# A change to a kernel

A Trainium2 kernel in raw Bass. Each change is traced through the code before it is run; then its result is given, and at the end why.

## The inputs

From the reference program:

~~~python
D_MODEL = 2048
BATCH = 1
SEQ = 256
DEPTH = 1
DEC_BATCH = 1
DEC_SEQ = 32
PAST_LEN = 128
CHUNK = 64
N_META = 16
D_RNN = 2560
N_RNN_BLOCKS = 16
RNN_BLOCK = D_RNN // N_RNN_BLOCKS
CONV_W = 4
LRU_C = 8.0
N_HEADS_M = 8
DV_M = D_MODEL // N_HEADS_M
DQK_M = DV_M // 2
HQK = N_HEADS_M * DQK_M
HV = N_HEADS_M * DV_M
N_GROUPS = 4
EXPERTS_PER_GROUP = 4
N_EXPERTS = N_GROUPS * EXPERTS_PER_GROUP
TOP_K_IN_GROUP = 2
D_EXPERT = 512
IN_SIZES = (D_RNN, D_RNN, HQK, HQK, HV, HV, 2 * N_HEADS_M, D_MODEL, D_MODEL)
N_IN = 2 * D_RNN + 2 * HQK + 2 * HV + 2 * N_HEADS_M + 2 * D_MODEL
EPS = 1e-6
kernel_name = "hawk_mlstm_hmoe_streaming_step"
F32 = jnp.float32
~~~

The reference program's inputs, by name, type and shape:

~~~text
x_prompt: float32 [1, 256, 2048]
x_sample: float32 [1, 32, 2048]
state_rglru_conv: float32 [1, 1, 3, 2560]
state_rglru_h: float32 [1, 1, 2560]
state_mlstm_C: float32 [1, 1, 8, 128, 256]
state_mlstm_n: float32 [1, 1, 8, 128]
state_mlstm_m: float32 [1, 1, 8]
meta_tokens: float32 [16, 2048]
norm1_w: float32 [1, 2048]
w_in: float32 [1, 2048, 15376]
b_gates: float32 [1, 16]
conv_w: float32 [1, 4, 2560]
conv_b: float32 [1, 2560]
rg_a_w: float32 [1, 16, 160, 160]
rg_a_b: float32 [1, 2560]
rg_x_w: float32 [1, 16, 160, 160]
rg_x_b: float32 [1, 2560]
rg_lambda: float32 [1, 2560]
mlstm_norm_w: float32 [1, 2048]
w_proj_rnn: float32 [1, 2560, 2048]
w_proj_mlstm: float32 [1, 2048, 2048]
w_out: float32 [1, 2048, 2048]
norm2_w: float32 [1, 2048]
w_router_group: float32 [1, 2048, 4]
b_router_group: float32 [1, 4]
w_router_expert: float32 [1, 2048, 16]
b_router_expert: float32 [1, 16]
w_exp_gate: float32 [1, 16, 2048, 512]
w_exp_up: float32 [1, 16, 2048, 512]
w_exp_down: float32 [1, 16, 512, 2048]
norm_f_w: float32 [2048]
~~~

## The kernel

This version passes the check below. Parts that the changes do not touch are left out, as marked.

~~~python
def build(nc, A, O):
    import concourse.bass as bass
    from concourse import mybir
    from contextlib import ExitStack
    F32, I32, F32R = mybir.dt.float32, mybir.dt.int32, mybir.dt.float32r
    ACT, ALU, AX = mybir.ActivationFunctionType, mybir.AluOpType, mybir.AxisListType
    P = 128
    NM, DM = A["meta_tokens"].shape
    NP, NS = A["x_prompt"].shape[1], A["x_sample"].shape[1]
    TP = NM + NP
    T = TP + NS
    DR = A["conv_w"].shape[2]
# ... lines 13 to 15 left out
    NG, NE = A["w_router_group"].shape[2], A["w_router_expert"].shape[2]
    EG = NE // NG
    DE = A["w_exp_gate"].shape[3]
    EPS = 1e-6
    KD = DM // P
    KR = DR // P
    KE = DE // P
    TT = [(0, P), (P, P), (2 * P, T - 2 * P)]
    NL = TT[2][1]
    PL = TP - 2 * P
# ... lines 26 to 37 left out
    CAP = P // 2
    NPAIR = NE // 2
    MAXR = -(-T // CAP)
    ROUND_ROWS = NE * CAP
    SLOTS = MAXR * ROUND_ROWS
# ... lines 43 to 49 left out
    xn2_rows = nc.dram_tensor("xn2_rows", (T, DM), F32)
    slot_token = nc.dram_tensor("slot_token", (SLOTS + P, 1), I32)
    slot_out = nc.dram_tensor("slot_out", (SLOTS, DM), F32)
    ctx = ExitStack()
    with ctx:
# ... lines 55 to 60 left out
        def sem(name):
            return ctx.enter_context(nc.semaphore(name))
# ... lines 63 to 73 left out
        before = sb("before", [P, P])
        tri = sb("tri", [P, TP])
        trl = sb("trl", [NL, NL])
# ... lines 77 to 82 left out
        small = sb("small", [P, 24])
# ... lines 84 to 90 left out
        HALF = 3 * DM
        xtok = XGf[:, 0:HALF].rearrange("p (a b) -> p a b", a=3)
        xntok = XGf[:, HALF:2 * HALF].rearrange("p (a b) -> p a b", a=3)
        vstage = HBf[:, 0:3 * P].rearrange("p (a b) -> p a b", a=3)
        junk = HBf[:, 512:512 + DM]
# ... lines 96 to 107 left out
        DW = T + TP - P - NS + NL
# ... lines 109 to 115 left out
        li, lf, bc, gg, wp, ws, t0, t1 = (ml(T)[0:NH] for _ in range(8))
# ... lines 117 to 120 left out
        slot_i = sb("slot_i", [P, 2, 3], I32)
# ... lines 122 to 127 left out
        SC = [(P, 0, TP, 0), (P, TP, TP - P, P), (NL, TP + TP - P, NL, 2 * P)]
# ... lines 129 to 134 left out
        junk2 = HBf[:, 8000:8000 + DM]
        xn2t = HBf[:, KD // 4 * BW:KD // 4 * BW + KD * T].rearrange("p (k t) -> p k t", k=KD)
        rows = HBf[:, 0:DM]
        xs = rounded("xs", "HB", DM, 2 * DM).rearrange("p (k e c) -> p k e c", k=KD, e=2)
        ysb = HBf[:, 3 * DM:5 * DM].rearrange("p (e n) -> p e n", e=2)
# ... lines 140 to 147 left out
        HC = KE * CAP
# ... lines 149 to 153 left out
        add2 = tri[:, 0:CAP]
# ... lines 155 to 169 left out
        y1 = xntok
        y2 = HBf[:, 0:HALF].rearrange("p (a b) -> p a b", a=3)
        nb2, nbf = OGf[:, 0:DM], OGf[:, DM:2 * DM]
        rt_at = [2 * DM]
# ... lines 174 to 185 left out
        w1, w2, slf = rt(1), rt(1), rt(2)
# ... lines 187 to 194 left out
        TOUCH = {(i, j) for (b_, _, _, i, _) in PIECES for j in range(GT)
# ... lines 196 to 228 left out
        rounds_ready = sem("rounds_ready")
# ... lines 230 to 294 left out
        y_out = sem("y_out")
        y_free = sem("y_free")
        x_loaded = sem("x_loaded")
        ss_init = sem("ss_init")
        ss_done = sem("ss_done")
        var_ready = sem("var_ready")
        std_ready = sem("std_ready")
        lam_abs = sem("lam_abs")
        lam_exp = sem("lam_exp")
        gelu_done = sem("gelu_done")
        gated = sem("gated")
        a_ready = sem("a_ready")
        sq_ready = sem("sq_ready")
        sqrt_done = sem("sqrt_done")
        z_abs = sem("z_abs")
        z_exp = sem("z_exp")
        mrow_ready = sem("mrow_ready")
        row_exp = sem("row_exp")
        og_ready = sem("og_ready")
        d_ready = sem("d_ready")
        wi_ready = sem("wi_ready")
        w_ready = sem("w_ready")
        vr_ready = sem("vr_ready")
        sr_ready = sem("sr_ready")
        mg_ready = sem("mg_ready")
        cn_stored = sem("cn_stored")
        nb_loaded = sem("nb_loaded")
        ss2_done = sem("ss2_done")
        var2 = sem("var2")
        std2 = sem("std2")
        cols_e = sem("cols_e")
        exps_e = sem("exps_e")
        silu_done = sem("silu_done")
        fin_ss = sem("fin_ss")
        fin_sq = sem("fin_sq")
        fin_var = sem("fin_var")
        fin_std = sem("fin_std")
# ... lines 332 to 341 stand in the diff
        idx_loaded = sem("idx_loaded")
        y_stored = sem("y_stored")
        pool_steps = sem("pool_steps")
        def wait_apart(eng, reached, counter, value):
            value = eng.to_reg(value)
            eng.wait_ge(reached, 1)
            eng.wait_ge(counter, value)
        class Steps:
            def __init__(self, eng, counter):
                self.eng, self.counter, self.base, self.n = eng, counter, 0, 0
            def step(self, ins, beside=None):
                ins.then_inc(self.counter, 1)
                self.n += 1
                if beside is None:
                    self.eng.wait_ge(self.counter, self.base + self.n)
                else:
                    wait_apart(self.eng, beside, self.counter, self.base + self.n)
            def enter(self, i, per):
                self.start, self.per = self.base + self.n, per
                self.base, self.n = self.start + i * per, 0
            def leave(self, count):
                assert self.n == self.per, (self.n, self.per)
                self.base, self.n = self.start + count * self.per, 0
        block = ctx.enter_context(nc.Block())
        @block.sync
        def _(sp):
            def rows_of(name, k):
                return A[name].rearrange("a (k f) -> (a k) f", k=k)
            r = 0
            for name, k in (("norm1_w", KD), ("norm2_w", KD), ("mlstm_norm_w", KD), ("conv_b", KR),
                            ("rg_a_b", KR), ("rg_x_b", KR), ("rg_lambda", KR)):
                sp.dma_start(vstage[r:r + k, 0, :], rows_of(name, k)).then_inc(vec_loaded, 16)
                r += k
            sp.dma_start(vstage[0:CW * KR, 1, :], A["conv_w"][0].rearrange("w (k f) -> (w k) f", k=KR)).then_inc(vec_loaded, 16)
            sp.dma_start(vstage[CW * KR:VB_ROWS, 1, :], A["state_rglru_h"][0].rearrange("a (k f) -> (a k) f", k=KR)).then_inc(vec_loaded, 16)
            sp.dma_start(vstage[0:VC_ROWS, 2, :], A["state_rglru_conv"][0, 0].rearrange("w (k f) -> (w k) f", k=KR)).then_inc(vec_loaded, 16)
            def load_params():
                sp.dma_start(wgif[:, :, :], w_in[:, :, C_GIF:C_GIF + 2 * NH]).then_inc(par_loaded, 16)
                sp.dma_start(wrt[:, :, 0:NG], A["w_router_group"][0].rearrange("(p k) n -> p k n", p=P)).then_inc(par_loaded, 16)
                sp.dma_start(wrt[:, :, NG:NG + NE], A["w_router_expert"][0].rearrange("(p k) n -> p k n", p=P)).then_inc(par_loaded, 16)
                sp.dma_start(gates8[:, 2:4], A["b_gates"][0].rearrange("(c h) -> h c", h=NH), allow_slow_non_contiguous=True).then_inc(par_loaded, 16)
                sp.dma_start(gates8[:, 0:1], A["state_mlstm_m"][0].rearrange("a h -> h a"), allow_slow_non_contiguous=True).then_inc(par_loaded, 16)
                sp.dma_start(nst[:, 2 * NH:3 * NH], A["state_mlstm_n"][0, 0].rearrange("h k -> k h"), allow_slow_non_contiguous=True).then_inc(par_loaded, 16)
            def chunk(n):
# ... lines 386 to 393 left out
                if n < N_PM:
                    c = C_MG + DM + (n - N_MG) * P
                    return w_in[:, :, c:c + P]
                w, c = (w_pm, n - N_PM) if n < N_OUT else (w_out, n - N_OUT)
                return w[:, :, c * P:(c + 1) * P]
            sp.wait_ge(x_loaded, 16 * 5)
            for n in range(G_MOE):
                if n >= 4:
                    sp.wait_ge(groups_done, n - 3)
                dst = ringf[:, n % 4 * CWORDS:(n % 4 + 1) * CWORDS]
                short = N_PR <= n < N_MG and (n - N_PR) % 5 == 4
                sp.dma_start(dst.rearrange("p (k n) -> p k n", k=KR - KD if short else KD), chunk(n)).then_inc(slot_full[n % 4], 16)
                if n == 3:
                    load_params()
            def expert_unit(e, k):
                if k < 4:
                    w, h = (w_eg if k < 2 else w_eu), KD // 2
                    return w[:, e, (k % 2) * h:(k % 2 + 1) * h, :].rearrange("p e k n -> p (e k) n")
                return w_ed[:, e, (k - 4) * (KE // 2):(k - 3) * (KE // 2), :].rearrange("p e k n -> p (e k) n")
            def unit_view(b, k):
                return ring[:, b, :].rearrange("p (k n) -> p k n", k=(KD // 2 if k < 4 else KE // 2))
            for b in (0, 2, 1, 3):
                sp.wait_ge(groups_done, G_MOE - 2 if b % 2 == 0 else G_MOE)
                if b == 2:
                    sp.wait_ge(t_split, G_MOE - 2)
                sp.dma_start(unit_view(b, b), expert_unit(slice(0, 1), b)).then_inc(slot_full[b], 16)
            sp.wait_ge(rounds_ready, 1)
            n = sp.value_load(nrounds[0:1, 0:1], min_val=1, max_val=MAXR)
            def pair(q, turn):
                for u in range(4, 12):
                    sp.wait_ge(groups_done, turn * 12 + (G_MOE + u - 3))
                    sp.dma_start(unit_view(u % 4, u % 6), expert_unit(bass.ds(q * 2 + u // 6, 1), u % 6)
                                 ).then_inc(slot_full[u % 4], 16)
            with sp.Fori(0, n * NPAIR - 1) as t:
                pair(t % NPAIR, t)
                for b in range(4):
                    sp.wait_ge(groups_done, t * 12 + (G_MOE + 8 + b + 1))
                    sp.dma_start(unit_view(b, b), expert_unit(bass.ds(((t + 1) % NPAIR) * 2, 1), b)).then_inc(slot_full[b], 16)
            pair(NPAIR - 1, n * NPAIR - 1)
            sp.wait_ge(groups_done, n * (NPAIR * 12) + (G_MOE - 12 + 8 + 1))
# ... lines 434 to 439 stand in the diff
                if t >= 4:
                    on_dve, count = EVAC[t - 4]
                    pe.wait_ge(dve_evac if on_dve else act_evac, count)
            def product(n, t, rhs_high, rhs_low, ready=None):
                pe.wait_ge(t_rest, n + 1)
                bank_free(t)
                hi, lo, dst = high[n % 4], low[n % 4], bank[t % 4][:, 0:T]
                for k in range(KD):
                    if ready is not None:
                        pe.wait_ge(ready, k + 1)
                    pe.matmul(dst, hi[:, k, :], rhs_high(k), start=(k == 0), stop=False)
                    pe.matmul(dst, hi[:, k, :], rhs_low(k), start=False, stop=False)
                    last = pe.matmul(dst, lo[:, k, :], rhs_high(k), start=False, stop=(k == KD - 1))
                last.then_inc(groups_done, 1)
            def xh(k):
                return x_high[:, k, :]
            def xl(k):
                return x_low[:, k, :]
            pe.wait_ge(consts_ready, 1)
            pe.wait_ge(vec_loaded, 16 * NVEC)
            for c, n in ((0, P), (1, VB_ROWS), (2, VC_ROWS)):
                last = pe.transpose(bank[4][:, c * P:c * P + n], vstage[0:n, c, :], ident[0:n, 0:n])
            last.then_inc(vec_transposed, 1)
            def turn_x(k):
                for i, (t, n) in enumerate(TT):
                    last = pe.transpose(bank[1 + k % 7][:, t:t + n], xntok[0:n, i, k * P:(k + 1) * P], ident[0:n, 0:n])
                last.then_inc(x_transposed, 1)
            pe.wait_ge(vec_ready, 1)
            pe.wait_ge(xn_ready, 3)
            for k in range(7):
                turn_x(k)
            pe.wait_ge(t_rest, 1)
            for k in range(KD):
                pe.wait_ge(xnt_ready, k + 1)
                pe.matmul(bank[0][:, 0:T], high[0][:, k, :], xh(k), start=(k == 0), stop=False)
                pe.matmul(bank[0][:, 0:T], high[0][:, k, :], xl(k), start=False, stop=False)
# ... lines 476 to 493 left out
            def turn_v(n):
                u = V_SEQ[n]
                pe.wait_ge(vt_ready, u + 1)
                for i, (t, m) in enumerate(TT):
# ... lines 498 to 505 left out
            def numerators(h):
# ... lines 507 to 510 left out
                for b, lt in ((5, None), (6, 0), (7, 1)):
# ... lines 512 to 516 left out
                    pe.matmul(bank[b][:, 2 * P:TP], left(2, NL), dw[0:NL, c:c + PL], start=False, stop=False)
                    pe.matmul(bank[b][:, TP:T], left(2, NL), dw[0:NL, c + PL:c + NL], start=False, stop=False)
# ... lines 519 to 521 left out
            def keys_and_squares(h):
                for i, (t, n) in enumerate(TT):
# ... lines 524 to 530 left out
            def states(h):
                pe.wait_ge(kp_ready, h + 1)
                for c in range(2):
                    dst = bank[6][:, 0:DV] if c == 0 else bank[7][:, 0:1]
                    for i, (t, n) in enumerate(TT):
# ... lines 536 to 538 left out
                    r_ = HB[0:NL, h, HV0 + 2 * DV:HV0 + 3 * DV] if c == 0 else ones[0:NL, 0:1]
                    last = pe.matmul(dst, ks[0:NL, :], r_, start=True, stop=True)
                last.then_inc(pe_cn, 1)
            for n in range(1, N_PR):
# ... lines 543 to 560 left out
                if n == N_GIF + 4:
                    pe.wait_ge(rows_t, 1)
                    for c, row in enumerate((gg, wp, ws)):
                        for i, (t, m) in enumerate(TT):
# ... lines 565 to 613 left out
            for i, (t, n) in enumerate(TT):
# ... lines 615 to 623 left out
            for k in range(KD):
                if k >= 4:
                    pe.wait_ge(xn2t_ready, k - 3)
                for i, (t, n) in enumerate(TT):
# ... lines 628 to 632 left out
            for i, (t, n) in enumerate(TT):
# ... lines 634 to 638 left out
            for i, (t, n) in enumerate(TT):
                for j in range(i + 1):
                    m = TT[j][1]
                    pe.matmul(bank[5][0:n, i * NE:(i + 1) * NE], (before if j == i else ones)[0:m, 0:n],
                              picked[0:m, j, :], start=(j == 0), stop=(j == i))
            for j, (_, m) in enumerate(TT):
# ... lines 645 to 648 left out
            pe.wait_ge(rounds_ready, 1)
            nr = pe.value_load(nrounds[0:1, 0:1], min_val=1, max_val=MAXR)
# ... lines 651 to 658 left out
            with pe.Fori(0, nr * NPAIR) as p:
                for e in range(2):
# ... lines 661 to 677 left out
                    if e == 1:
                        pe.wait_ge(y_out, p * 2 + 2)
                        gather_transpose(p + 2)
                    pe.wait_ge(h_act, p * 2 + (e + 1))
                    for c in range(2):
                        pe.wait_ge(gu_copied, p * 4 + (2 * e + c + 3))
                        for j in range(KE):
                            last = pe.matmul(bank[6][:, (c * KE + j) * CAP:(c * KE + j + 1) * CAP],
# ... lines 686 to 688 left out
                    if e == 0:
                        pe.wait_ge(y_out, p * 2 + 1)
                    else:
                        pe.wait_ge(xgt_ready, p + 2)
                    for u in range(2):
                        ru = 6 * e + 4 + u
                        for c in range(2):
# ... lines 696 to 698 left out
                            hh, hl = hs_high[:, k * CAP:(k + 1) * CAP], hs_low[:, k * CAP:(k + 1) * CAP]
                            for b in range(4):
                                dst = bank[b][0:CAP, 0:DE]
# ... lines 702 to 708 left out
        def _(act):
            own = Steps(act, act_steps)
            def load_x(done):
                split = [(0, NM, P - NM), (P - NM, 0, P), (2 * P - NM, 0, PL)]
                act.dma_start(xtok[0:NM, 0, :], A["meta_tokens"]).then_inc(done, 16)
                for i, (r, p0, n) in enumerate(split):
                    act.dma_start(xtok[p0:p0 + n, i, :], A["x_prompt"][0, r:r + n, :]).then_inc(done, 16)
                act.dma_start(xtok[PL:NL, 2, :], A["x_sample"][0]).then_inc(done, 16)
# ... lines 717 to 719 left out
            for i, (t, n) in enumerate(TT):
                act.activation(junk[0:n], xtok[0:n, i, :], ACT.Square, accum_out=small[0:n, i:i + 1]).then_inc(ss_done, 1)
                act.wait_ge(ss_done, i + 1)
            act.wait_ge(var_ready, 1)
            act.activation(small[:, 3:6], small[:, 3:6], ACT.Sqrt).then_inc(std_ready, 1)
# ... lines 725 to 777 left out
            def gate_roots(g):
                act.wait_ge(sq_ready, g + 1)
                for j in range(GT):
                    last = act.activation(RT[j], RT[j], ACT.Sqrt, scale=-1.0)
# ... lines 782 to 785 left out
            def weights_of(h):
# ... lines 787 to 790 left out
                for i, (rows_, c, n, t) in enumerate(SC):
# ... lines 792 to 798 left out
            def roots_of(h):
                act.wait_ge(vr_ready, h + 1)
                act.activation(rd, rd, ACT.Sqrt).then_inc(sr_ready, 1)
# ... lines 802 to 890 left out
            for i, (t, n) in enumerate(TT):
                act.wait_ge(x2_ready, (i + 1) * (KD // 4))
                act.activation(junk2[0:n], xtok[0:n, i, :], ACT.Square, accum_out=small[0:n, 9 + i:10 + i]).then_inc(ss2_done, 1)
                act.wait_ge(ss2_done, i + 1)
            act.wait_ge(var2, 1)
            act.activation(small[:, 12:15], small[:, 12:15], ACT.Sqrt).then_inc(std2, 1)
# ... lines 897 to 900 left out
            act.wait_ge(rounds_ready, 1)
            act.wait_ge(xn2_stored, 16 * 3)
            nr = act.value_load(nrounds[0:1, 0:1], min_val=1, max_val=MAXR)
            def split_weights(p, ru):
                b = ru % 4
                act.wait_ge(slot_full[b], (p * 3 + (ru // 4 + LOADS_MOE[b] + 1)) * 16)
                for c in range(2):
                    if c == 0:
                        act.wait_ge(halves_used, p * 12 + (ru + 1))
                    else:
                        act.wait_ge(groups_done, p * 12 + (G_MOE + ru - 1))
                    act.activation(w_high[(2 * ru + c) % 4], half(w_raw[b], c), ACT.Copy).then_inc(w_split, 1)
            def split_rows(p1):
                act.wait_ge(rows_t_done, p1)
                for b in range(4):
                    act.activation(xs[:, 4 * b:4 * b + 4, :, 0:CAP],
                                   bank[b][:, :].rearrange("p (k e c) -> p k e c", k=4, e=2), ACT.Copy).then_inc(xs_high, 1)
            def copy_gu(p, e, c):
                act.wait_ge(groups_done, p * 12 + (G_MOE + 6 * e + 2 * c + 2))
                if c == 0:
                    act.wait_ge(gu_summed, p * 2 + (e + 1))
                act.activation(gu[:, c, :].rearrange("p (k q) -> p q k", k=KE),
                               bank[4 + c][:, 0:DE].rearrange("p (q k) -> p q k", k=KE), ACT.Copy).then_inc(gu_copied, 1)
            act.sem_inc(gu_summed, 1)
            split_weights(0, 0)
            split_rows(1)
            with act.Fori(0, nr * NPAIR) as p:
                for e in range(2):
                    for u in range(1, 4):
                        split_weights(p, 6 * e + u)
                    copy_gu(p, e, 0)
                    split_weights(p, 6 * e + 4)
                    copy_gu(p, e, 1)
                    act.wait_ge(gu_summed, p * 2 + (e + 2))
                    act.wait_ge(h_act, p * 2 + (e + 1))
                    act.activation(sg, bank[6][:, 0:HC], ACT.Silu).then_inc(silu_done, 1)
                    if e == 1:
# ... lines 938 to 948 stand in the diff
            step = own.step
            def log1p(e, s, s2, p):
                step(v.tensor_scalar(s, e, 2.0, None, ALU.add))
                step(v.reciprocal(s, s))
                step(v.tensor_tensor(s, s, e, ALU.mult))
                step(v.tensor_tensor(s2, s, s, ALU.mult))
                step(v.tensor_scalar(p, s2, 1.0 / 15, None, ALU.mult))
                for c in (13, 11, 9, 7, 5, 3):
                    step(v.scalar_tensor_tensor(out=p, in0=p, scalar=1.0 / c, in1=s2, op0=ALU.add, op1=ALU.mult))
                step(v.scalar_tensor_tensor(out=p, in0=p, scalar=1.0, in1=s, op0=ALU.add, op1=ALU.mult))
                step(v.tensor_scalar(p, p, 2.0, None, ALU.mult))
            def root_mean(a, b, n_, ready, rooted):
                v.tensor_scalar(small[:, b:b + 3], small[:, a:a + 3], 1.0 / n_, EPS, ALU.mult, ALU.add).then_inc(ready, 1)
                v.wait_ge(rooted, 1)
            v.sem_inc(cn_ready, 1)
            v.memset(small[:, :], 1.0).then_inc(ss_init, 1)
            v.wait_ge(vec_transposed, 1)
            for c, n in ((0, P), (1, VB_ROWS), (2, VC_ROWS)):
                last = v.tensor_copy(vec[:, c * P:c * P + n], bank[4][:, c * P:c * P + n])
            last.then_inc(vec_ready, 1)
            v.wait_ge(vec_ready, 1)
            lam = vec[:, V_LM:V_LM + KR]
            v.scalar_tensor_tensor(out=AB[:, 0, 0:KR], in0=lam, scalar=-1.0, in1=lam, op0=ALU.mult, op1=ALU.max).then_inc(lam_abs, 1)
            v.wait_ge(slot_full[0], 16)
            step(v.tensor_copy(high[0], raw[0]))
            v.tensor_tensor(low[0], raw[0], high[0].bitcast(F32), ALU.subtract).then_inc(t_rest, 1)
            v.wait_ge(ss_done, 3)
            root_mean(0, 3, DM, var_ready, std_ready)
            step(v.reciprocal(small[:, 6:9], small[:, 3:6]))
            for i, (t, n) in enumerate(TT):
                v.tensor_scalar(xntok[0:n, i, :], xtok[0:n, i, :], small[0:n, 6 + i:7 + i], None, ALU.mult).then_inc(xn_ready, 1)
            def rest(n):
                v.wait_ge(t_split, n)
                v.tensor_tensor(low[n % 4], raw[n % 4], high[n % 4].bitcast(F32), ALU.subtract).then_inc(t_rest, 1)
            rest(1)
            for k in range(KD):
# ... lines 985 to 991 left out
            def conv(k):
# ... lines 993 to 997 left out
                step(v.tensor_scalar(tmp, xr[:, 0:CONV], tap(0), vec[:, V_CB + k:V_CB + k + 1], ALU.mult, ALU.add))
                for w in range(1, CW - 1):
                    step(v.scalar_tensor_tensor(out=tmp, in0=xr[:, w:w + CONV], scalar=tap(w), in1=tmp, op0=ALU.mult, op1=ALU.add))
                v.scalar_tensor_tensor(out=xr[:, 0:CONV], in0=xr[:, CW - 1:CW - 1 + CONV], scalar=tap(CW - 1), in1=tmp,
                                       op0=ALU.mult, op1=ALU.add).then_inc(conv_done, 1)
                v.wait_ge(conv_done, k + 1)
            def decays():
# ... lines 1005 to 1007 left out
                step(v.tensor_tensor(CL[:, :], CL[:, :], AB[:, 0, 0:KR], ALU.add))
# ... lines 1009 to 1014 left out
            def gate_norms(g):
                v.wait_ge(a_ready, g + 1)
                for j in range(GT):
                    step(v.tensor_tensor(tmp, AB[:, j, :], AB[:, j, :], ALU.mult))
                    last = v.scalar_tensor_tensor(out=RT[j], in0=tmp, scalar=1.0, in1=RT[j], op0=ALU.add, op1=ALU.mult)
# ... lines 1020 to 1022 left out
            def scans(g):
# ... lines 1024 to 1030 left out
                for j in range(GT):
                    last = v.tensor_tensor_scan(RT[j], AB[:, j, :], XG[:, g * GT + j, 0:CONV], 0.0, ALU.mult, ALU.add)
# ... lines 1033 to 1043 left out
            def rows_a():
                v.wait_ge(gif_done, 1)
                v.wait_ge(par_loaded, 16 * NPAR)
                v.tensor_scalar(li, bank[4][0:NH, 0:T], gates8[:, 2:3], None, ALU.add)
                step(v.tensor_copy(lf, bank[4][32:32 + NH, 0:T]))
                step(v.tensor_scalar(lf, lf, gates8[:, 3:4], None, ALU.add))
                v.scalar_tensor_tensor(out=t0, in0=lf, scalar=-1.0, in1=lf, op0=ALU.mult, op1=ALU.max).then_inc(z_abs, 1)
            def rows_b():
# ... lines 1052 to 1055 left out
                v.tensor_tensor_scan(bc[:, 0:TP], t1[:, 0:TP], lf[:, 0:TP], 0.0, ALU.mult, ALU.add)
                step(v.tensor_tensor_scan(bc[:, TP:T], t1[:, TP:T], lf[:, TP:T], 0.0, ALU.mult, ALU.add))
            def rows_c():
# ... lines 1059 to 1062 left out
                step(v.tensor_tensor(t1, bc, t0, ALU.add))
# ... lines 1064 to 1071 left out
            def tokens_of_gates():
                v.wait_ge(gt_mm, 1)
                for i, (t, n) in enumerate(TT):
# ... lines 1075 to 1077 left out
            def values_in(t):
# ... lines 1079 to 1082 left out
                v.tensor_copy(dst[0:NL, 2, :], bank[t % 4][0:NL, 2 * P:3 * P]).then_inc(dve_evac, 1)
            def state_out(h):
# ... lines 1085 to 1087 left out
                v.scalar_tensor_tensor(out=nst[:, h + NH:h + NH + 1], in0=nst[:, 2 * NH + h:2 * NH + h + 1], scalar=hb16[:, h:h + 1],
                                       in1=bank[7][:, 1:2], op0=ALU.mult, op1=ALU.add)
                v.scalar_tensor_tensor(out=cn[:, DV:2 * DV], in0=c0, scalar=hb16[:, h:h + 1], in1=bank[6][:, DV:2 * DV],
                                       op0=ALU.mult, op1=ALU.add).then_inc(cn_ready, 1)
# ... lines 1092 to 1097 left out
            def decay_weights(h):
                v.wait_ge(pe_scores, h + 1)
                v.tensor_tensor(dw[:, 0:TP], bank[5][:, 0:TP], tri[:, 0:TP], ALU.add)
                v.tensor_tensor(dw[:, TP:2 * TP - P], bank[5][:, P:TP], tri[:, 0:TP - P], ALU.add)
                c = SC[2][1]
                v.tensor_tensor(dw[0:NL, c:c + NL], bank[5][0:NL, 2 * P:T], trl[:, :], ALU.add).then_inc(d_ready, 1)
# ... lines 1104 to 1107 left out
                v.tensor_tensor(dw[0:NL, c:c + NL], dw[0:NL, c:c + NL], bank[4][0:NL, c:c + NL], ALU.mult).then_inc(sw_ready, 1)
            def divide(h):
# ... lines 1110 to 1113 left out
                step(v.reciprocal(rd, rd))
                v.tensor_tensor(hh[:, 0:T], bank[6][:, 0:T], rd, ALU.mult)
                v.tensor_tensor(hh[:, T:2 * T], bank[7][:, 0:T], rd, ALU.mult).then_inc(h_ready, 1)
            def head_out(h):
                v.wait_ge(pe_kt, h + 1)
                for i, (t, n) in enumerate(TT):
                    v.tensor_scalar(kp[0:n, i * DQK:(i + 1) * DQK], bank[4][0:n, i * P:i * P + DQK],
                                    gtok[0:n, i, h + NH:h + NH + 1], None, ALU.mult)
                v.tensor_scalar(ks[0:NL], bank[4][0:NL, 2 * P:2 * P + DQK],
                                gtok[0:NL, 2, h + 2 * NH:h + 2 * NH + 1], None, ALU.mult).then_inc(kp_ready, 1)
                v.wait_ge(pe_ss, h + 1)
                v.wait_ge(h_ready, h + 1)
                v.tensor_scalar(rd, bank[5][:, 0:T], 1.0 / DV, EPS, ALU.mult, ALU.add).then_inc(vr_ready, 1)
                v.wait_ge(sr_ready, h + 1)
                step(v.reciprocal(rd, rd))
# ... lines 1129 to 1226 left out
            def merge(i):
# ... lines 1228 to 1231 left out
                v.tensor_tensor(r_, r_, m, ALU.add).then_inc(dve_evac, 1)
# ... lines 1233 to 1257 left out
            for i, (t, n) in enumerate(TT):
                for q in range(KD // 4):
# ... lines 1260 to 1262 left out
                    v.tensor_tensor(xtok[0:n, i, c], xtok[0:n, i, c], bank[u % 4][0:n, :], ALU.add).then_inc(x2_ready, 1)
            v.wait_ge(ss2_done, 3)
            root_mean(9, 12, DM, var2, std2)
            step(v.reciprocal(small[:, 15:18], small[:, 12:15]))
            v.wait_ge(nb_loaded, 16 * 4)
            for i, (t, n) in enumerate(TT):
                v.scalar_tensor_tensor(out=xntok[0:n, i, :].rearrange("p (k q) -> p q k", k=KD),
                                       in0=xtok[0:n, i, :].rearrange("p (q k) -> p q k", k=KD),
                                       scalar=small[0:n, 15 + i:16 + i],
# ... lines 1272 to 1281 left out
            for i, (t, n) in enumerate(TT):
                v.tensor_tensor(gl[0:n, i, :], bank[4][0:n, i * R:i * R + NG], brt[0:n, 0:NG], ALU.add)
                last = v.tensor_tensor(el[0:n, i, :], bank[4][0:n, i * R + NG:(i + 1) * R], brt[0:n, NG:R], ALU.add)
# ... lines 1285 to 1299 left out
            step(v.tensor_reduce(ein, prod.rearrange("p a (g j) -> p a j g", g=NG), AX.X, ALU.add))
            first_max(ein, ekey, v1, o1)
            step(v.scalar_tensor_tensor(out=e2, in0=o1, scalar=NEG, in1=ein, op0=ALU.mult, op1=ALU.add))
# ... lines 1303 to 1310 left out
            v.tensor_tensor(picked, E1, E2, ALU.add).then_inc(chosen, 1)
            v.wait_ge(exps_e, 1)
            step(v.tensor_reduce(gw, gkey, AX.X, ALU.add))
            step(v.tensor_scalar(w1, ex, 1.0, None, ALU.add))
            step(v.tensor_tensor(w1, w1, gw, ALU.mult))
            step(v.reciprocal(w1, w1))
            step(v.tensor_tensor(w2, ex, w1, ALU.mult))
            v.wait_ge(rank_mm, 1)
            for i, (t, n) in enumerate(TT):
                last = v.tensor_copy(rk[0:n, i, :], bank[5][0:n, i * NE:(i + 1) * NE])
            step(last)
            step(v.tensor_tensor(sl, rk, kc[:, 0:NE].rearrange("p (a j) -> p a j", a=1).broadcast_to([P, 3, NE]), ALU.add))
            for m in range(1, MAXR):
                step(v.tensor_scalar(slt, rk, float(m * CAP), float(ROUND_ROWS - CAP), ALU.is_ge, ALU.mult))
                step(v.tensor_tensor(sl, sl, slt, ALU.add))
            for c, E_ in enumerate((E1, E2)):
                step(v.tensor_tensor(slt, E_, sl, ALU.mult))
                step(v.tensor_reduce(slf[:, :, c:c + 1], slt, AX.X, ALU.add))
            step(v.tensor_copy(slot_i[:, :, :], slf.rearrange("p a c -> p c a")))
            step(v.tensor_reduce(cmx[:, 0:1], bank[6][:, 0:NE], AX.X, ALU.max))
            step(v.memset(cmx[:, 1:2], 1.0))
            for m in range(1, MAXR):
                step(v.scalar_tensor_tensor(out=cmx[:, 1:2], in0=cmx[:, 0:1], scalar=float(m * CAP), in1=cmx[:, 1:2],
                                            op0=ALU.is_gt, op1=ALU.add))
            v.tensor_copy(nrounds[:, :], cmx[:, 1:2]).then_inc(rounds_ready, 1)
            v.sem_inc(h_act, 1)
            v.sem_inc(y_out, 1)
            v.wait_ge(rounds_ready, 1)
            nr = v.value_load(nrounds[0:1, 0:1], min_val=1, max_val=MAXR)
            def rest_of_weights(p, ru):
                for c in range(2):
                    v.wait_ge(w_split, p * 24 + (2 * ru + c + 1))
                    v.tensor_tensor(half(w_low[ru % 4], c), half(w_raw[ru % 4], c),
                                    w_high[(2 * ru + c) % 4].bitcast(F32), ALU.subtract).then_inc(w_rest, 1)
            def rest_of_rows(p):
                for b in range(4):
                    v.wait_ge(xs_high, p * 4 + (b + 1))
                    last = v.tensor_tensor(xs[:, 4 * b:4 * b + 4, :, CAP:2 * CAP],
                                           bank[b][:, :].rearrange("p (k e c) -> p k e c", k=4, e=2),
                                           xs[:, 4 * b:4 * b + 4, :, 0:CAP].bitcast(F32), ALU.subtract)
                last.then_inc(xgt_ready, 1)
            rest_of_weights(0, 0)
            for b in range(4):
                v.wait_ge(xs_high, b + 1)
                last = v.tensor_tensor(xs[:, 4 * b:4 * b + 4, :, CAP:2 * CAP],
                                       bank[b][:, :].rearrange("p (k e c) -> p k e c", k=4, e=2),
                                       xs[:, 4 * b:4 * b + 4, :, 0:CAP].bitcast(F32), ALU.subtract)
            last.then_inc(xgt_ready, 1)
            with v.Fori(0, nr * NPAIR) as p:
                for e in range(2):
                    for u in range(1, 5):
                        rest_of_weights(p, 6 * e + u)
                    v.wait_ge(silu_done, p * 2 + (e + 1))
                    v.tensor_tensor(hf, sg, bank[6][:, HC:2 * HC], ALU.mult).then_inc(h_steps, 1)
                    v.wait_ge(h_steps, p * 4 + (2 * e + 1))
                    v.tensor_copy(hs_high, hf).then_inc(h_steps, 1)
                    v.wait_ge(h_steps, p * 4 + (2 * e + 2))
                    v.tensor_tensor(hs_low, hf, hs_high.bitcast(F32), ALU.subtract).then_inc(h_act, 1)
                    if e == 1:
                        rest_of_rows(p + 1)
                    rest_of_weights(p, 6 * e + 5)
                    rest_of_weights(p, 6 * e + 6)
                    v.wait_ge(groups_done, p * 12 + (G_MOE + 6 * e + 6))
                    if e == 0:
                        v.wait_ge(y_free, p + 1)
# ... lines 1376 to 1393 stand in the diff
            step = own.step
            pool.memset(ones[:, :], 1.0)
            pool.memset(zeros_i[:, :], 0)
            for e in range(NE):
                pool.memset(kc[:, e:e + 1], float(e * CAP))
            for j in range(EG):
                pool.memset(kc[:, NE + j:NE + j + 1], float(EG - j))
            pool.memset(tri[:, :], 0.0)
            pool.memset(trl[:, :], 0.0)
            step(pool.memset(ident[:, :], 0.0))
            pool.affine_select(out=before[:, :], in_=ones[:, :], compare_op=ALU.is_gt, fill=0.0, base=0,
                               pattern=[[1, P]], channel_multiplier=-1)
            pool.affine_select(out=tri[:, :], in_=tri[:, :], compare_op=ALU.is_ge, fill=NEG, base=0,
                               pattern=[[1, TP]], channel_multiplier=-1)
            step(pool.affine_select(out=trl[:, :], in_=trl[:, :], compare_op=ALU.is_ge, fill=NEG, base=0,
                                    pattern=[[1, NL]], channel_multiplier=-1))
            step(pool.memset(trl[0:PL, PL:NL], NEG))
            pool.iota(tokid[:, :], pattern=[[P, 3]], base=0, channel_multiplier=1)
            pool.affine_select(out=ident[:, :], in_=ident[:, :], compare_op=ALU.not_equal, fill=1.0, base=0,
                               pattern=[[-1, P]], channel_multiplier=1).then_inc(consts_ready, 1)
            pool.wait_ge(consts_ready, 1)
            pool.dma_start(slot_token.rearrange("(p c) o -> p (c o)", p=P), zeros_i[:, :]).then_inc(zeroed, 16)
            pool.wait_ge(vec_ready, 1)
            pool.wait_ge(ss_done, 3)
            for m in range(2):
                for i in range(GT):
                    last = pool.memset(bd[m][i], 0.0)
            step(last)
            for g in range(G):
                for m, name in enumerate(("rg_a_w", "rg_x_w")):
                    if g > 0:
                        pool.wait_ge(gate_mm, (2 * g - 1 + m) * GT)
                    for b, r, n, i, p0 in PIECES:
                        c = RB * b - (i - 1) * P
                        pool.dma_start(bd[m][i][p0:p0 + n, c:c + RB], A[name][0, g * BG + b, r:r + n, :]).then_inc(bd_loaded[m], 16)
            C0 = A["state_mlstm_C"][0, 0]
            pool.wait_ge(gt_ready, 1)
            pool.dma_start(O["p_m"][0].rearrange("a h -> h a"), gates8[:, 4:5], allow_slow_non_contiguous=True).then_inc(out_stored, 16)
            pool.dma_start(O["s_m"][0].rearrange("a h -> h a"), gates8[:, 5:6], allow_slow_non_contiguous=True).then_inc(out_stored, 16)
            with pool.Fori(0, NH) as h:
                pool.wait_ge(cn_ready, h + 1)
                pool.dma_start(c0, C0[bass.ds(h, 1), :, :].rearrange("a k v -> (a k) v")).then_inc(c0_loaded, 16)
                wait_apart(pool, gt_ready, cn_ready, h + 2)
                pool.dma_start(O["p_C"][0, 0][bass.ds(h, 1), :, :].rearrange("a k v -> (a k) v"), cn[:, 0:DV]).then_inc(cn_stored, 16)
                pool.dma_start(O["s_C"][0, 0][bass.ds(h, 1), :, :].rearrange("a k v -> (a k) v"), cn[:, DV:2 * DV]).then_inc(cn_stored, 16)
                pool.wait_ge(cn_stored, h * 32 + 32)
            pool.dma_start(O["p_n"][0, 0].rearrange("h k -> k h"), nst[:, 0:NH], allow_slow_non_contiguous=True).then_inc(out_stored, 16)
            pool.dma_start(O["s_n"][0, 0].rearrange("h k -> k h"), nst[:, NH:2 * NH], allow_slow_non_contiguous=True).then_inc(out_stored, 16)
            pool.wait_ge(st_ready, 1)
            for c, s_ in enumerate("ps"):
                pool.dma_start(O[s_ + "_h"][0].rearrange("a (k f) -> (a k) f", k=KR), vec[0:KR, c * P:(c + 1) * P]).then_inc(out_stored, 16)
                pool.dma_start(O[s_ + "_conv"][0, 0].rearrange("w (k f) -> (w k) f", k=KR),
                               vec[KR:CW * KR, c * P:(c + 1) * P]).then_inc(out_stored, 16)
            pool.wait_ge(xn2_ready, 3)
            for i, (t, n) in enumerate(TT):
                pool.dma_start(xn2_rows[t:t + n, :], xntok[0:n, i, :]).then_inc(xn2_stored, 16)
            pool.wait_ge(zeroed, 16)
            pool.wait_ge(rounds_ready, 1)
            pool.tensor_tensor(add2[:, :], ident[:, 0:CAP], ident[:, CAP:P], ALU.add).then_inc(add2_ready, 1)
            for c in range(2):
                for i, (t, n) in enumerate(TT):
                    pool.indirect_dma_start(out=slot_token[:, :], out_offset=bass.IndirectOffsetOnAxis(ap=slot_i[0:n, c, i:i + 1], axis=0),
                                            in_=tokid[0:n, i:i + 1], in_offset=None).then_inc(perm_written, 16)
            pool.wait_ge(perm_written, 16 * 6)
            pool.wait_ge(xn2_stored, 16 * 3)
            nr = pool.value_load(nrounds[0:1, 0:1], min_val=1, max_val=MAXR)
            with pool.If(nr > 1):
                step(pool.memset(HBf[:, 2 * DM:3 * DM], 0.0))
                with pool.Fori(0, (SLOTS - ROUND_ROWS) // P) as k:
                    pool.dma_start(slot_out[bass.ds(k * P + ROUND_ROWS, P), :], HBf[:, 2 * DM:3 * DM]).then_inc(rest_zeroed, 16)
                pool.wait_ge(rest_zeroed, (SLOTS - ROUND_ROWS) // P * 16)
            with pool.Else():
                pool.nop()
            def gather(p, p1):
                pool.dma_start(gidx[:, :], slot_token[bass.ds(p * P, P), :]).then_inc(idx_loaded, 16)
                wait_apart(pool, rounds_ready, idx_loaded, p1 * 16)
                pool.indirect_dma_start(out=rows, out_offset=None, in_=xn2_rows[:, :],
                                        in_offset=bass.IndirectOffsetOnAxis(ap=gidx[:, :], axis=0)).then_inc(rows_gathered, 16)
            pool.sem_inc(y_free, 1)
            gather(0, 1)
            with pool.Fori(0, nr * NPAIR) as p:
# ... lines 1475 to 1503 stand in the diff
    from concourse import mybir
    from concourse.bass_utils import run_bass_kernel_spmd
    nc = bacc.Bacc("TRN2", target_bir_lowering=False, num_devices=1)
    arrays, A, O = {}, {}, {}
    for name, value in inputs.items():
        a = np.ascontiguousarray(value)
        arrays["in_" + name] = a
        A[name] = nc.dram_tensor("in_" + name, a.shape, mybir.dt.from_np(a.dtype), kind="ExternalInput").ap()
    shapes = {"y_p": inputs["x_prompt"].shape, "y_s": inputs["x_sample"].shape}
    for s, b in (("p", inputs["x_prompt"].shape[0]), ("s", inputs["x_sample"].shape[0])):
        for k, name in (("conv", "state_rglru_conv"), ("h", "state_rglru_h"), ("C", "state_mlstm_C"),
                        ("n", "state_mlstm_n"), ("m", "state_mlstm_m")):
            full = inputs[name].shape
            shapes[s + "_" + k] = (full[0], b) + tuple(full[2:])
    for key, shape in shapes.items():
        O[key] = nc.dram_tensor("out_" + key, tuple(shape), mybir.dt.float32, kind="ExternalOutput").ap()
    build(nc, A, O)
    r = run_bass_kernel_spmd(nc, [arrays], core_ids=[0]).results[0]
    return tuple(r["out_" + key] for key in shapes)
~~~

## The check

Each version is built for the chip and then run in the instruction-level simulator with its race detector on. The run must end, and the outputs must be finite and agree with the reference within bounds. A version can fail by a data race, a semaphore race, a deadlock, NaN or inf, wrong values, a read of memory that it has not written, or a refusal by the build. The simulator fills memory that was never written with NaN and refuses most reads of bytes that still belong to an earlier tile. The race detector takes semaphore waits and drains, with what follows from them, as order. Queue order serves between TensorE's matmuls and transposes, except in the row-tile case below; on another engine it does not order a compute instruction's write after an earlier compute instruction's read, whatever the distance. It also counts as data races, when nothing orders them, two engines on one PSUM bank and 32-partition quadrant, reads included; two matmuls from different row tiles of one tiling mode into one bank and quadrant; and two Pool instructions in which different Q7 cores both read or both write the same 16 partitions, the cores being counted from each operand's start partition. A wait on an engine's compute instruction covers its earlier compute instructions. Most reads of SBUF or PSUM bytes last written under another tensor's name are refused, padding included.

## Change 1, to the kernel above

~~~diff
--- before.py
+++ after.py
@@ -332,10 +332,11 @@
         cn_ready = sem("cn_ready")
         vec_ready = sem("vec_ready")
         xr_loaded = sem("xr_loaded")
-        y_loaded = [sem(f"y_loaded{i}") for i in range(3)]
+        y_loaded = [[sem(f"y_loaded{i}_{c}") for c in range(2)] for i in range(3)]
         fin_out = sem("fin_out")
         zeroed = sem("zeroed")
         out_stored = sem("out_stored")
+        rows_out = sem("rows_out")
         xn2_stored = sem("xn2_stored")
         perm_written = sem("perm_written")
         rest_zeroed = sem("rest_zeroed")
@@ -434,6 +435,11 @@
             sp.dma_start(unit_view(0, 0), expert_unit(slice(0, 1), 0)).then_inc(slot_full[0], 16)
             for b in range(4):
                 wait_apart(sp, rounds_ready, slot_full[b], n * (NPAIR * 3 * 16) + (LOADS_MOE[b] + (1 if b == 0 else 0)) * 16)
+            for i, (r, p0, n) in enumerate([(0, NM, P - NM), (P - NM, 0, P), (2 * P - NM, 0, PL)]):
+                sp.wait_ge(fin_out, i + 1)
+                sp.dma_start(O["y_p"][0, r:r + n, :], xtok[p0:p0 + n, i, :]).then_inc(rows_out, 16)
+            sp.dma_start(O["y_s"][0], xtok[PL:NL, 2, :]).then_inc(rows_out, 16)
+            sp.wait_ge(rows_out, 16 * 4)
         @block.tensor
         def _(pe):
             def bank_free(t):
@@ -938,11 +944,12 @@
                         split_rows(p + 2)
                     split_weights(p, 6 * e + 5)
                     split_weights(p, 6 * e + 6)
+            act.activation(small[:, 9:10], small[:, 9:10], ACT.Sqrt)
             for i, (t, n) in enumerate(TT):
                 act.wait_ge(fin_ss, i + 1)
                 act.activation(y1[0:n, i, :], xtok[0:n, i, :], ACT.Square, accum_out=small[0:n, 18 + i:19 + i]).then_inc(fin_sq, 1)
-            act.wait_ge(fin_var, 1)
-            act.activation(small[:, 21:24], small[:, 21:24], ACT.Sqrt).then_inc(fin_std, 1)
+                act.wait_ge(fin_var, i + 1)
+                act.activation(small[:, 21 + i:22 + i], small[:, 21 + i:22 + i], ACT.Sqrt).then_inc(fin_std, 1)
         @block.vector
         def _(v):
             own = Steps(v, dve_steps)
@@ -1376,18 +1383,36 @@
                     for b in range(4):
                         last = v.tensor_copy(ysb[0:CAP, e, b * DE:(b + 1) * DE], bank[b][0:CAP, 0:DE])
                     last.then_inc(y_out, 1)
-            for i, (t, n) in enumerate(TT):
-                v.wait_ge(y_loaded[i], 16 * 2)
-                step(v.scalar_tensor_tensor(out=xtok[0:n, i, :], in0=y1[0:n, i, :], scalar=w1[0:n, i, :],
-                                            in1=xtok[0:n, i, :], op0=ALU.mult, op1=ALU.add))
-                v.scalar_tensor_tensor(out=xtok[0:n, i, :], in0=y2[0:n, i, :], scalar=w2[0:n, i, :],
-                                       in1=xtok[0:n, i, :], op0=ALU.mult, op1=ALU.add).then_inc(fin_ss, 1)
-            v.wait_ge(fin_sq, 3)
-            root_mean(18, 21, DM, fin_var, fin_std)
-            step(v.reciprocal(small[:, 0:3], small[:, 21:24]))
-            for i, (t, n) in enumerate(TT):
+            def take(i, c):
+                t, n = TT[i]
+                v.wait_ge(y_loaded[i][c], 16)
+                if c == 0:
+                    step(v.scalar_tensor_tensor(out=xtok[0:n, i, :], in0=y1[0:n, i, :], scalar=w1[0:n, i, :],
+                                                in1=xtok[0:n, i, :], op0=ALU.mult, op1=ALU.add))
+                else:
+                    v.scalar_tensor_tensor(out=xtok[0:n, i, :], in0=y2[0:n, i, :], scalar=w2[0:n, i, :],
+                                           in1=xtok[0:n, i, :], op0=ALU.mult, op1=ALU.add).then_inc(fin_ss, 1)
+            def mean(i):
+                v.wait_ge(fin_sq, i + 1)
+                v.tensor_scalar(small[:, 21 + i:22 + i], small[:, 18 + i:19 + i], 1.0 / DM, EPS, ALU.mult, ALU.add).then_inc(fin_var, 1)
+            def scaled(i):
+                t, n = TT[i]
+                v.wait_ge(fin_std, i + 1)
+                step(v.reciprocal(small[:, i:i + 1], small[:, 21 + i:22 + i]))
                 v.scalar_tensor_tensor(out=xtok[0:n, i, :], in0=xtok[0:n, i, :], scalar=small[0:n, i:i + 1],
                                        in1=nbf[0:n], op0=ALU.mult, op1=ALU.mult).then_inc(fin_out, 1)
+            take(0, 0)
+            take(0, 1)
+            take(1, 0)
+            mean(0)
+            take(1, 1)
+            scaled(0)
+            take(2, 0)
+            mean(1)
+            take(2, 1)
+            scaled(1)
+            mean(2)
+            scaled(2)
         @block.gpsimd
         def _(pool):
             own = Steps(pool, pool_steps)
@@ -1475,29 +1500,28 @@
                 pool.wait_ge(rows_gathered, (p + 1) * 16)
                 pool.wait_ge(rows_t_done, p + 1)
                 gather(p + 1, p + 2)
-                pool.wait_ge(y_out, p * 2 + 3)
-                pool.dma_start(slot_out[bass.ds(p * P, P), :].rearrange("(e s) n -> s e n", e=2), ysb[0:CAP]).then_inc(y_stored, 16)
-                pool.wait_ge(y_stored, (p + 1) * 16)
+                for e in range(2):
+                    pool.wait_ge(y_out, p * 2 + (e + 2))
+                    pool.dma_start(slot_out[bass.ds(p * P + e * CAP, CAP), :], ysb[0:CAP, e, :]).then_inc(y_stored, 16)
+                pool.wait_ge(y_stored, p * 32 + 32)
                 pool.sem_inc(y_free, 1)
-            wait_apart(pool, rounds_ready, y_stored, nr * (NPAIR * 16))
+            wait_apart(pool, rounds_ready, y_stored, nr * (NPAIR * 32))
             wait_apart(pool, rounds_ready, rows_gathered, nr * (NPAIR * 16) + 16)
             wait_apart(pool, rounds_ready, xgt_ready, nr * NPAIR + 1)
             wait_apart(pool, rounds_ready, groups_done, nr * (NPAIR * 12) + G_MOE)
             def results(table):
                 for i, (t, n) in enumerate(TT):
+                    if i > 0:
+                        pool.wait_ge(y_loaded[i - 1][0], 16)
                     for c, dst in enumerate((y1, y2)):
                         pool.indirect_dma_start(out=dst[0:n, i, :], out_offset=None, in_=table,
-                                                in_offset=bass.IndirectOffsetOnAxis(ap=slot_i[0:n, c, i:i + 1], axis=0)).then_inc(y_loaded[i], 16)
+                                                in_offset=bass.IndirectOffsetOnAxis(ap=slot_i[0:n, c, i:i + 1], axis=0)).then_inc(y_loaded[i][c], 16)
             with pool.If(nr > 1):
                 results(slot_out[:, :])
             with pool.Else():
                 results(slot_out[0:ROUND_ROWS, :])
-            pool.wait_ge(fin_out, 3)
-            for i, (r, p0, n) in enumerate([(0, NM, P - NM), (P - NM, 0, P), (2 * P - NM, 0, PL)]):
-                pool.dma_start(O["y_p"][0, r:r + n, :], xtok[p0:p0 + n, i, :]).then_inc(out_stored, 16)
-            pool.dma_start(O["y_s"][0], xtok[PL:NL, 2, :]).then_inc(out_stored, 16)
             pool.wait_ge(cn_stored, 32 * NH)
-            pool.wait_ge(out_stored, 16 * 12)
+            pool.wait_ge(out_stored, 16 * 8)
 def kernel(**inputs):
     import numpy as np
     import concourse.bacc as bacc
~~~

### Trace

1. The diff in order.
- `y_loaded` becomes three pairs of semaphores, and `rows_out` is new.
- SP gains four output stores from `xtok`, gated by `fin_out`, and a wait for `rows_out` 64.
- ACT gains an in-place Sqrt of `small[:, 9:10]`. Its final root goes from one three-column instruction to one column per tile.
- DVE's ending becomes `take`, `mean` and `scaled` in an interleaved order.
- Pool stores each half of `ysb` separately, so `y_stored` rises by 32 per trip.
- `results` gains a wait between tiles.
- Pool's four output stores go, and its `out_stored` total falls from 192 to 128.

2. Geometry. TP = 16 + 256 = 272, T = 304, NL = 48, PL = 16, CAP = 64, NPAIR = 8 and MAXR = 5. The semaphore count grows by 4. The Trainium skill's overview gives 256 per core. The full list is partly left out, so no total is formed; nothing printed suggests it is near the limit.

3. SP stores. Do the rows match?
- i=0 stores `xtok[16:128, 0]` to y_p rows 0..111.
- i=1 stores `xtok[0:128, 1]` to rows 112..239.
- i=2 stores `xtok[0:16, 2]` to rows 240..255.
- y_s takes `xtok[16:48, 2]`, 32 rows.

These are the removed stores' slices. `sp.wait_ge(fin_out, i + 1)` meets DVE's increments, which come only from `scaled(0)`, `scaled(1)`, `scaled(2)` in that order, so value 1 means tile 0. The y_s store follows the wait for 3. While SP reads tile 0, DVE works on tiles 1 and 2, which are other bytes. No later instruction writes a tile again after its `scaled`. These are plain same-dtype copies, legal from SP. Four increments of 16 give 64, which is waited for in full. Closed.

4. Pool's total. The remaining `out_stored` DMAs are two for m, two for n, and two for each of "ps", so 2+2+4 = 8, or 128. `pool.wait_ge(out_stored, 16 * 8)` agrees. The removed `fin_out` wait guarded only the removed stores.

5. Half stores of `ysb`. `y_out` starts at 1 by `v.sem_inc(y_out, 1)`. Trip p raises it to 2p+2 after e=0 and 2p+3 after e=1. Pool waits `p * 2 + (e + 2)`:
- p=0: 2, then 3.
- p=3: 8, then 9.
- The last trip at nr=1, p=7: 16, then 17.

The increment sits on the last of four bank copies, and the check lets it cover the earlier ones. Destination rows were e*64+s by the old rearrange; now they start at p*128+e*64 and span 64 rows, the same map. The source `ysb[0:CAP, e, :]` is 64 x 2048, matching the destination.

6. Can DVE overwrite `ysb` under a store? During trip p the e=0 store may be in flight while DVE writes half e=1, which is disjoint. At trip p+1, DVE's e=0 waits `y_free` p+2. Pool posts that only after `pool.wait_ge(y_stored, p * 32 + 32)`: 32 at p=0, 128 at p=3, 256 at p=7. Half e=1 of trip p+1 follows the same wait in DVE order. Each wait asks for the whole sum issued so far. The DMA page of the Trainium skill warns that two DMAs sharing a semaphore can satisfy an intermediate count too early; here no intermediate value is used. The end wait nr*(8*32) is 256 at nr=1 and 1280 at nr=5, agreeing with the trips.

7. Could the earlier wait for half 0 block a peer? Pool calls `gather(p + 1, p + 2)` before either store wait, as before, so PE's transpose of the next rows has its data. The e=0 wait is met before the e=1 wait that already stood there. No cycle.

8. `results`. Six gathers each own a semaphore, and DVE waits 16 on exactly the one that fills the operand it reads. For i=1 Pool waits `y_loaded[0][0]`, raised by a DMA already issued; i=2 waits `y_loaded[1][0]`. Both If arms do this identically. The table is complete because the `y_stored` wait precedes it. `y2` covers HB words 0..6143 and `ysb` begins at 6144. The waits for `rows_gathered`, `xgt_ready` and `groups_done`, which free `rows`, `xs` and their readers, are kept.

9. ACT's new Sqrt. Who wrote `small[:, 9]`? The tile-0 Square with `accum_out=small[0:n, 9 + i:10 + i]`, n = 128, so all partitions, under that name, and ACT waited `ss2_done`. DVE's read of columns 9..11 raised `var2`, which ACT waited for before this write. No later printed reader uses column 9. The value is a sum of squares, nonnegative and finite. Square(0) touches column 18, not 9.

10. DVE's order by hand: take(0,0) with a step; take(0,1) gives `fin_ss` 1; take(1,0); mean(0) waits `fin_sq` 1; take(1,1) gives `fin_ss` 2; scaled(0) waits `fin_std` 1; take(2,0); mean(1) waits `fin_sq` 2; take(2,1) gives 3; scaled(1); mean(2); scaled(2). ACT runs Square(0), waits `fin_var` 1, Sqrt, then Square(1) on `fin_ss` 2, and so on. Is there a cycle? Square(0) needs only take(0,1). Sqrt(0) needs mean(0), which needs Square(0). Square(1) needs take(1,1), which follows mean(0). Sqrt(1) needs mean(1), whose only earlier blockers are scaled(0) and tile 2's gather. Tile 2 repeats this. None.

11. Accesses in that chain. `take(i,1)` reads `xtok` written by `take(i,0)`, whose step waits. `scaled(i)` rereads and overwrites `xtok[i]` with no direct wait on `take(i,1)`. The VectorE page of the Trainium skill warns that program order does not protect a read after write there. The order arrives through ACT: Square(i) waits `fin_ss` i+1, and `mean(i)` waits `fin_sq` i+1 before `scaled(i)`. That also ends ACT's read of `xtok[i]`. ACT's write of `y1[i]` follows DVE's stepped read of it, while Pool's gathers target other tiles.

12. Columns of `small`. Mean i reads 18+i and writes 21+i; ACT roots 21+i after `fin_var` i+1; the reciprocal reads it after `fin_std` i+1 and writes column i, followed by a step before its use as a scalar. Column 20 is accumulated on only 48 partitions; the others hold the initial memset 1.0, so nothing unwritten is read. EPS and 1/DM are unchanged.

13. Weighing. No fault survives. The riskiest new access is `scaled(i)` rewriting `xtok` between ACT's Square and SP's store. It is closed by `v.wait_ge(fin_sq, i + 1)` on one side and `sp.wait_ge(fin_out, i + 1)` on the other. The split `ysb` store comes second and is closed by the full-sum wait on `y_stored`. The forecast is a clean run; the residual doubt lies in left-out lines.

Verdict before the run: it passes the check (chance of passing: 90 in 100).

### Result

The version passed the check.

## Why change 1 passed

A near version failed with a semaphore race:

~~~text
SemaphoreRace: Pool (I-14185) waits for semaphore $217 y_loaded0 >= 16, which can be met by Pool (I-14179) (incremented it to 16) and also by Pool (I-14182) (incremented it to 32): on hardware the wait may pass after either.
~~~

From that version to this one:

~~~diff
--- before.py
+++ after.py
@@ -333,8 +333,9 @@
         vec_ready = sem("vec_ready")
         xr_loaded = sem("xr_loaded")
-        y_loaded = [sem(f"y_loaded{i}") for i in range(3)]
+        y_loaded = [[sem(f"y_loaded{i}_{c}") for c in range(2)] for i in range(3)]
         fin_out = sem("fin_out")
         zeroed = sem("zeroed")
         out_stored = sem("out_stored")
+        rows_out = sem("rows_out")
         xn2_stored = sem("xn2_stored")
         perm_written = sem("perm_written")
@@ -437,6 +438,7 @@
             for i, (r, p0, n) in enumerate([(0, NM, P - NM), (P - NM, 0, P), (2 * P - NM, 0, PL)]):
                 sp.wait_ge(fin_out, i + 1)
-                sp.dma_start(O["y_p"][0, r:r + n, :], xtok[p0:p0 + n, i, :]).then_inc(out_stored, 16)
-            sp.dma_start(O["y_s"][0], xtok[PL:NL, 2, :]).then_inc(out_stored, 16)
+                sp.dma_start(O["y_p"][0, r:r + n, :], xtok[p0:p0 + n, i, :]).then_inc(rows_out, 16)
+            sp.dma_start(O["y_s"][0], xtok[PL:NL, 2, :]).then_inc(rows_out, 16)
+            sp.wait_ge(rows_out, 16 * 4)
         @block.tensor
         def _(pe):
@@ -1384,6 +1386,6 @@
             def take(i, c):
                 t, n = TT[i]
+                v.wait_ge(y_loaded[i][c], 16)
                 if c == 0:
-                    v.wait_ge(y_loaded[i], 16 * 2)
                     step(v.scalar_tensor_tensor(out=xtok[0:n, i, :], in0=y1[0:n, i, :], scalar=w1[0:n, i, :],
                                                 in1=xtok[0:n, i, :], op0=ALU.mult, op1=ALU.add))
@@ -1511,8 +1513,8 @@
                 for i, (t, n) in enumerate(TT):
                     if i > 0:
-                        pool.wait_ge(y_loaded[0], 16 * i)
+                        pool.wait_ge(y_loaded[i - 1][0], 16)
                     for c, dst in enumerate((y1, y2)):
                         pool.indirect_dma_start(out=dst[0:n, i, :], out_offset=None, in_=table,
-                                                in_offset=bass.IndirectOffsetOnAxis(ap=slot_i[0:n, c, i:i + 1], axis=0)).then_inc(y_loaded[i], 16)
+                                                in_offset=bass.IndirectOffsetOnAxis(ap=slot_i[0:n, c, i:i + 1], axis=0)).then_inc(y_loaded[i][c], 16)
             with pool.If(nr > 1):
                 results(slot_out[:, :])
@@ -1520,5 +1522,5 @@
                 results(slot_out[0:ROUND_ROWS, :])
             pool.wait_ge(cn_stored, 32 * NH)
-            pool.wait_ge(out_stored, 16 * 12)
+            pool.wait_ge(out_stored, 16 * 8)
 def kernel(**inputs):
     import numpy as np
~~~

The easiest place to break was the new wait between gathers in `results`. It acts while both gathers of the preceding tile may still be in flight, and it asks for only one of them.

The near version raised one semaphore from both: each gather had `.then_inc(y_loaded[i], 16)`, and Pool then waited `pool.wait_ge(y_loaded[0], 16 * i)`, which is 16 before tile 1. Its message says that `y_loaded0 >= 16` can be met by I-14179, reaching 16, and also by I-14182, reaching 32. These are likely the tile-0 gathers into `y1` and `y2`, and I-14185 the first instruction behind the wait. The rule behind the message: a wait may not be satisfiable by either of two increments, unless the one it does not count is ordered after the wait or after the increments that it counts. The Trainium skill's DMA page gives the ground: engines finish independently, so in-flight DMAs that share a semaphore can fill one another's count.

Here `.then_inc(y_loaded[i][c], 16)` gives each gather its own semaphore. `pool.wait_ge(y_loaded[i - 1][0], 16)` names only the `y1` gather and asks for its full 16. DVE waits `v.wait_ge(y_loaded[i][c], 16)` on the very operand it reads. Only one arm of the If runs, so nothing else raises that semaphore.

On a chip. No chip run of this version is shown, and a pass in the simulator leaves that open.

The trace in hindsight. The forecast was right. Step 8 decided it: one semaphore per gather, waited for at its full 16. The near run confirms that, with the two gathers unordered, the partial wait needs this separation, though step 13 ranked `scaled(i)` and the `ysb` store as riskier.

Step 10 has one false phrase: mean(1)'s "only earlier blockers are scaled(0) and tile 2's gather". `take(1, 1)` with `y_loaded[1][1]` also precedes it, and `mean(1)` itself waits `fin_sq` 2. No cycle arises, since Square(1) needs only `fin_ss` 2 and, through ACT's order, `fin_var` 1, both of which DVE raises before mean(1).

The pass settles for the checker the `fin_sq`/`fin_var`/`fin_std` chain, the full-sum `y_stored` waits and the semaphore count. Steps 2 and 9 leaned partly on left-out lines.

To carry over. When a wait is added between DMAs whose shared semaphore was until then awaited only at its full total, check that no two in-flight DMAs can both meet the partial value; one semaphore per DMA, awaited at its full 16, removes the ambiguity.
